# A change to a kernel

A Trainium2 kernel in Tile. Each change is traced through the code before it is run; then its result is given, and at the end why.

## The inputs

From the reference program:

~~~python
D_MODEL = 1024
BATCH = 1
SEQ = 256
DEPTH = 2
GRID_W = 64
CTX_LEN = 256
D_MIX = D_MODEL
BRANCH = D_MIX // 4
HEAD_DIM = 64
BRANCH_HEADS = BRANCH // HEAD_DIM
SSD_HEADS = BRANCH_HEADS
SSD_GROUPS = 2
SSD_STATE = 128
SSD_BC = SSD_GROUPS * SSD_STATE
SSD_CONV = 5
SSD_CONV_CH = BRANCH + 2 * SSD_BC
SSD_CHUNK = 2 * GRID_W
GM_CHUNK = 2 * GRID_W
GM_HEADS = BRANCH_HEADS
GM_HEAD_DIM = BRANCH // GM_HEADS
SC_CONV = 3
CF_CONV = 31
D_FF = 2816
N_EXPERTS = 8
TOP_K = 2
E_FF = 3584
N_DENSE = (DEPTH + 1) // 2
N_MOE = DEPTH // 2
IN_WIDTHS = (SSD_CONV_CH, 2 * SSD_HEADS, BRANCH, 2 * BRANCH, 3 * BRANCH, 2 * BRANCH)
IN_COLS = sum(IN_WIDTHS)
IN_SPLITS = tuple(int(s) for s in np.cumsum(IN_WIDTHS)[:-1])
SSD_CTX_COLS = SSD_CONV_CH + 2 * SSD_HEADS
kernel_name = 'hybrid_ssd_gmlp_conv_moe_dit'
~~~

The reference program's inputs, by name, type and shape:

~~~text
x: float32 [1, 256, 1024]
c: float32 [1, 1024]
ctx: float32 [1, 256, 1024]
c_ctx: float32 [1024]
mod_w: float32 [2, 1024, 6144]
mod_b: float32 [2, 6144]
norm1_g: float32 [2, 1024]
norm2_g: float32 [2, 1024]
w_in: float32 [2, 1024, 2824]
w_out: float32 [2, 1024, 1024]
ssd_conv_w: float32 [2, 5, 768]
ssd_conv_b: float32 [2, 768]
ssd_dt_bias: float32 [2, 2, 4]
ssd_a_log: float32 [2, 2, 4]
ssd_d: float32 [2, 4]
ssd_norm_g: float32 [2, 256]
gm_norm_g: float32 [2, 256]
gm_norm_b: float32 [2, 256]
gm_ws: float32 [2, 4, 128, 128]
gm_bs: float32 [2, 4, 128]
sc_conv_w: float32 [2, 3, 256]
cf_conv_w: float32 [2, 31, 256]
cf_conv_b: float32 [2, 256]
cf_norm_g: float32 [2, 256]
cf_norm_b: float32 [2, 256]
ffn_w1: float32 [1, 1024, 2816]
ffn_w3: float32 [1, 1024, 2816]
ffn_w2: float32 [1, 2816, 1024]
moe_router: float32 [1, 1024, 8]
moe_w1: float32 [1, 8, 1024, 3584]
moe_w3: float32 [1, 8, 1024, 3584]
moe_w2: float32 [1, 8, 3584, 1024]
final_norm_g: float32 [1024]
~~~

## The kernel

This version passes the check below. Parts that the changes do not touch are left out, as marked.

~~~python
from contextlib import ExitStack
import numpy as np
import concourse.bass as bass
import concourse.tile as tile
from concourse import mybir
from concourse.masks import make_identity
F32 = mybir.dt.float32
F32R = mybir.dt.float32r
BF16 = mybir.dt.bfloat16
I32 = mybir.dt.int32
AF = mybir.ActivationFunctionType
ALU = mybir.AluOpType
AX = mybir.AxisListType
PSUM = bass.MemoryType.PSUM
D = 1024
KB = 8
NEG = -1.0e30
DFF_CH = 11
EFF_CH = 7
NE = 8
CAP = 128
_P = {}
# ... lines 23 to 28 left out
NPAR = _n
_XBC, _DT, _Z, _U, _V, _GB, _GC, _XI, _CA, _CG = 0, 768, 776, 1032, 1288, 1544, 1800, 2056, 2312, 2568
WIN_UNITS = {"cf0": (_CA, _CG), "cf1": (_CA + 128, _CG + 128), "xs": (_XBC, _XBC + 128),
             "B": (_XBC + 256, _XBC + 384), "C": (_XBC + 512, _XBC + 640), "u": (_U, _U + 128),
             "z": (_Z, _Z + 128), "sc0": (_GC, _XI), "sc1": (_GB, _GC + 128), "sc2": (_XI + 128, _GB + 128)}
WIN_ORDER = list(WIN_UNITS)
MIX_ORDER = (4, 5, 0, 1, 2, 3, 6, 7)
K_CF, K_GM, K_SC, K_SSD = 6, 4, 0, 2
class Net:
    def __init__(self, tc, d, dump=None):
        self.tc, self.nc, self.d = tc, tc.nc, d
        self.dump = dump or {}
        self.uid = 0
        self.late, self.late1, self.npe = 800, 400, 15
        self.ahead = 5000
        self.sp, self.nt1, self.ndg = (6000, 6000), 6, 3
        self.order = ("vdt xbc cf z sc gm cf_end", "vdt cf xbc z sc gm cf_end")
        self.pins = (False, False)
        self.nraw, self.rpri = 10, 8000
        self.gstep, self.gfrom = 1, 1
        self.g, self.rowp, self.gb4 = {}, 8000, (1, 2)
        self.kact, self.nnorm = [(1, 4, 7)] * 3, 0
        self.mpin = 2
        self.mdve, self.dlate = (1, 1, 1), 0
        self.f1, self.ff = 2, [0] + [3] * 9 + [0]
    def nm(self, s):
        self.uid += 1
        return f"{s}_{self.uid}"
    def dbg(self, key, src):
        if key in self.dump:
            self.nc.sync.dma_start(self.d[self.dump[key]], src)
    def t2(self, shape=(128, 512), dt=F32, tag="t2"):
        return self.T.tile(list(shape), dt, tag=tag, name=self.nm(tag))
    def b4(self, shape=(128, 1024)):
        return self.T.tile(list(shape), F32, tag="b4", name=self.nm("b4"))
    def bank(self, shape=(128, 512), tag="mm"):
        return self.ps.tile(list(shape), F32, tag=tag, name=self.nm(tag))
    def small(self, n, tag):
        return self.S.tile([128, n], F32, tag=tag, name=self.nm(tag))
    def load_raw(self, src, n=2048, tag="raw"):
        if tag == "raw":
            pool, bufs = self.R[self.nload % len(self.R)]
            self.nload += 1
        else:
            pool, bufs = self.W, 1
        raw = pool.tile([128, self.wcols if tag == "raw" else n], F32, tag=tag, name=self.nm(tag), bufs=bufs)
        self.nc.sync.dma_start(raw[:, :n], src)
        return raw
    def split_unit(self, src, n=2048):
        if self.pre:
            return self.pre.pop(0)
        with self.tc.high_priority(offset=self.ahead):
            return self.split(self.load_raw(src, n), n, self.W)
    def split(self, raw, n, pool):
        nc = self.nc
        h, parts, wd = n // 2, [], 1056 if pool is self.W1 else 1024
        for j in range(2):
            s1 = pool.tile([128, wd], F32R, tag="s1", name=self.nm("s1"), bufs=4)
            s2 = pool.tile([128, wd], F32R, tag="s2", name=self.nm("s2"), bufs=4)
            r = raw[:, h * j:h * j + h]
            nc.scalar.copy(s1[:, :h], r)
            nc.vector.tensor_tensor(s2[:, :h], r, s1[:, :h].bitcast(F32), op=ALU.subtract)
            parts.append((s1, s2))
        def cols(a, b):
            s1, s2 = parts[a // h]
            return s1[:, a % h:a % h + b - a], s2[:, a % h:a % h + b - a]
        return cols
    def mm3(self, out, a, b, first, last):
        mm = self.nc.tensor.matmul
        mm(out, a[0], b[0], start=first, stop=False)
        mm(out, a[0], b[1], start=False, stop=False)
        mm(out, a[1], b[0], start=False, stop=last)
    def constants(self, tmp):
        nc, C = self.nc, self.C
        self.ident = C.tile([128, 128], F32, name="ident")
        make_identity(nc, self.ident)
        ones = C.tile([128, 128], F32, name="ones")
        nc.vector.memset(ones, 1.0)
        self.ones = ones
        zer = tmp.tile([128, 128], F32, name="zer")
        nc.vector.memset(zer, 0.0)
        C1 = self.C1
        def tri(name, src, fill, pattern, mult, op, C=C1):
            t = C.tile([128, 128], F32, name=name)
            nc.gpsimd.affine_select(out=t, in_=src, compare_op=op, fill=fill, base=0,
                                    pattern=[[pattern, 128]], channel_multiplier=mult)
            return t
# ... lines 116 to 118 left out
        self.mskf, self.mskb, self.identb = (C1.tile([128, 128], BF16, name=n) for n in ("mskf", "mskb", "identb"))
# ... lines 120 to 122 left out
        self.mhalf = C.tile([128, 4], F32, name="mhalf")
        nc.vector.memset(self.mhalf, -0.5)
    def par(self, l):
        p = self.C1.tile([128, NPAR], F32, tag="par", name=self.nm("par"))
        self.nc.scalar.dma_start(p, self.d["par"][l])
        return {k: p[:, a:b] for k, (a, b) in _P.items()}
    def rsqrt(self, out, var, eps, n, scale=1.0):
        self.nc.vector.tensor_scalar(out, var, scale, eps, op0=ALU.mult, op1=ALU.add)
        self.nc.gpsimd.tensor_tensor(out, out, self.mhalf[:, :n], op=ALU.pow)
    def mod_bank(self, l, b):
# ... lines 133 to 138 left out
        for k in range(8):
            if l == 0 and b == 0 and k < 6:
                if k % 2 == 0:
                    two = (self.XM if k == 4 else self.X).tile([128, 2, 2048], F32, tag=("X1", "X2", "mix")[k // 2],
                                                                name=self.nm("mraw"))
                raw = two[:, k % 2]
                nc.sync.dma_start(raw, self.d["mod_w"][l, b, k])
            else:
                raw = self.load_raw(self.d["mod_w"][l, b, k], tag="raw" if l == 0 and b == 0 and k == 7 else "mraw")
            for g in range(4):
                m = nc.tensor.matmul(ps[32 * g:32 * g + 32, :], self.cs[:, k], raw[:, 512 * g:512 * g + 512],
                                     start=False, stop=(k == 7), tile_position=(0, 32 * g))
                if g == 0 and self.pin:
                    self.tc.keep_in_program_order(m)
            yield
        self.mod_row(b, ps)
        yield
    def mod_bank_dve(self, b):
# ... lines 157 to 159 left out
        for v in vs:
            acc[v] = [self.F.tile([128, 1024], F32, tag=f"ma{j}", name=self.nm("ma"), bufs=1) for j in range(2)] if v == 0 \
                else [self.b4() for j in range(2)]
        for k in range(8):
            raw = self.load_raw(self.d["mod_w"][1, b, k], tag="mraw")
            with self.tc.high_priority(offset=-self.dlate):
                for v in vs:
                    c = self.cs[:, k, v:v + 1]
                    for j in range(2):
                        w = raw[:, 1024 * j:1024 * j + 1024]
                        if k == 0:
                            m = nc.vector.tensor_scalar(acc[v][j], w, c, None, op0=ALU.mult)
                        else:
                            m = nc.vector.scalar_tensor_tensor(acc[v][j], w, c, acc[v][j], op0=ALU.mult, op1=ALU.add)
                        if self.mpin > 1 or (self.mpin == 1 and k == 0):
                            self.tc.keep_in_program_order(m)
            yield
# ... lines 177 to 183 left out
                nc.tensor.matmul(o, self.sel[:, v], acc[v][g // 2][:, 512 * (g % 2):512 * (g % 2) + 512],
                                 start=False, stop=(v == vs[-1]), tile_position=(0, 32 * g))
        self.mod_row(b, ps)
        yield
    def mod_row(self, b, ps):
        nc = self.nc
        row = (self.C if b == 2 else self.C1).tile([128, 512], F32, tag=f"mrow{b}", name=self.nm("mrow"))
        nc.scalar.copy(row, ps)
        gs = ((0, 1, 2, 3), (2, 3), (0, 1))[b]
        pt = self.bank((128, 4, 128), tag="mod")
        for q in range(4):
            nc.tensor.transpose(pt[:, q], row[:, 128 * q:128 * q + 128], self.ident)
        for g in gs:
            i = 2 * b + g // 2
            nc.vector.tensor_copy(self.modc_next[:, i, :, 4 * (g % 2):4 * (g % 2) + 4],
                                  pt[:, :, 32 * g:32 * g + 2].rearrange("p q v -> p v q"))
        self.mrow_next[b] = row
    def gate(self, row, g0, v):
        out = self.b4()
        for j in range(2):
            r = 32 * (g0 + j) + v
            ps = self.bank(tag="mod")
            self.nc.tensor.matmul(ps, self.ident[:, r:r + 1].to_broadcast([128, 128]), row, start=True, stop=True)
            self.nc.scalar.copy(out[:, 512 * j:512 * j + 512], ps)
        return out
    def mod_coef(self, ng, i_sc, tag):
        A = (self.C if tag == "A2" else self.C1).tile([128, 2, 8], F32, tag=tag, name=self.nm(tag))
        self.nc.vector.scalar_tensor_tensor(A, self.modc[:, i_sc], 1.0, ng[:, None, :].to_broadcast([128, 2, 8]),
                                            op0=ALU.add, op1=ALU.mult)
        return A
    def sq(self, ss, t, q, src):
        self.nc.scalar.activation(self.t2()[:, :src.shape[1]], src, AF.Square, accum_out=ss[:, t, q:q + 1])
    def rms(self, ss, t):
        r = self.small(1, "rstd")
        self.nc.vector.tensor_reduce(r, ss[:, t], axis=AX.X, op=ALU.add)
        self.rsqrt(r, r, 1e-6, 1, scale=1.0 / D)
        return r
    def rms_diag(self, ss, t):
        if t == 2:
            self.gt = self.b4() if self.nnorm in self.gb4 else self.t2()
        self.g[t] = self.gt[:, 128 * t:128 * t + 128]
        self.nc.vector.tensor_scalar(self.g[t], self.ident, self.rms(ss, t), None, op0=ALU.mult)
    def norm_mod(self, rows, A, i_sh):
        nc = self.nc
        X1 = self.X.tile([128, 8, 512], F32R, tag="X1", name=self.nm("X1"))
        X2 = self.X.tile([128, 8, 512], F32R, tag="X2", name=self.nm("X2"))
        kact = self.kact[self.nnorm]
        self.nnorm += 1
        for v in (1, 0):
            s = slice(256 * v, 256 * v + 256)
            for k in range(8):
                pt = self.bank((128, 256))
                for j in range(2):
                    nc.tensor.matmul(pt[:, 128 * j:128 * j + 128], rows[2 * v + j][:, 128 * k:128 * k + 128], self.g[2 * v + j],
                                     start=True, stop=True)
                h = self.t2((128, 256), tag="t1")
                sh, sc = self.modc[:, i_sh, v, k:k + 1], A[:, v, k:k + 1]
                nc.scalar.activation(X1[:, k, s], pt, AF.Identity, bias=sh, scale=sc)
# ... lines 242 to 247 left out
    def proj_cm(self, w, blk, X, s):
        ps = self.bank()
        for k in range(8):
            c = 256 * k + 128 * blk
            self.mm3(ps[:, s], w(c, c + 128), (X[0][:, k, s], X[1][:, k, s]), k == 0, k == 7)
        return ps
    def proj_tm(self, w, n, X, t):
        ps = self.bank()
        ts = slice(128 * t, 128 * t + 128)
        for k in range(8):
            self.mm3(ps[:, :n], (X[0][:, k, ts], X[1][:, k, ts]), w(n * k, n * k + n), k == 0, k == 7)
        return ps
    def win_unit(self, l, name):
        return self.split_unit(self.d["w_in"][l, WIN_ORDER.index(name)])
    def seqs(self, ap, n):
        return ap.rearrange("p (s t) -> p s t", t=256)[:, :n]
    def conv(self, acc, src, w, bias, n, centre=True, skip=()):
# ... lines 265 to 277 left out
    def centre(self, acc, src, w, bias, n):
        c = w.shape[1] // 2
        if bias is None:
            self.nc.scalar.activation(self.seqs(acc, n), self.seqs(src, n), AF.Copy, scale=w[:, c:c + 1])
        else:
            self.nc.scalar.activation(self.seqs(acc, n), self.seqs(src, n), AF.Identity, scale=w[:, c:c + 1], bias=bias)
    def layer_norm(self, out, src, n):
        nc = self.nc
        mv = self.small(8, "mv").rearrange("p (t c) -> p t c", c=2)
        for j in range(n):
            st = self.small(6, "bn")
            nc.vector.bn_stats(st, src[j])
            nc.vector.bn_aggr(mv[:, j], st)
        r = self.small(4, "rstd4")
        self.rsqrt(r[:, :n], mv[:, :n, 1], 1e-5, n)
        for j in range(n):
            nc.vector.tensor_scalar(out[j], src[j], mv[:, j, 0:1], r[:, j:j + 1], op0=ALU.subtract, op1=ALU.mult)
    def mixer(self, l, X, p, fill):
        nc = self.nc
        full = l == 0
        nt = 4 if full else 2
        ns = nt // 2
        NT = 128 * nt
        sx = slice(0, NT)
        mix = self.XM.tile([128, 8, 512], F32, tag="mix", name=self.nm("mix"))
        st = dict(l=l, X=X, p=p, mix=mix, nt=nt, ns=ns, sx=sx, fill=fill)
        for part in self.order[l].split():
            getattr(self, "mx_" + part)(st)
        return mix
    def mx_vdt(self, st):
        nc, p, nt = self.nc, st["p"], st["nt"]
        w = self.split_unit(self.d["w_vdt"][st["l"]], 2112)
        v = st["v"] = self.b4((128, 4, 256))
        dtr = self.small(32, "dtr").rearrange("p (t c) -> p t c", c=8)
        for t in (2, 3, 0, 1):
# ... lines 313 to 317 left out
        with self.tc.high_priority(offset=self.sp[st["l"]]):
            self.ssd_dt(dtr, p)
            if st["ns"] == 1:
                st["E"] = {(t, r): self.ssd_decay(t, r, self.M.tile([128, 4, 128], F32, tag="E", name=self.nm("E")))
                           for t in range(nt) for r in range(2)}
        st["fill"](self.f1 if st["l"] else 2)
    def mx_xbc(self, st):
        nc, p, ns, l = self.nc, st["p"], st["ns"], st["l"]
        bc = st["bc"] = self.M.tile([128, 2, 512], F32, tag="bc", name=self.nm("bc"))
        cc = st["cc"] = self.M.tile([128, 2, 256 * ns], F32, tag="cc", name=self.nm("cc"))
        xbc = [self.t2(), self.t2()] + [bc[:, j] for j in range(2)] + [cc[:, j] for j in range(2)]
        for i, name in enumerate(("xs", "B", "C")):
            w = self.win_unit(l, name)
            n2 = 2 if name != "C" else ns
            for j in range(2):
                b = 2 * i + j
                s = slice(0, 256 * n2)
                ps = self.proj_cm(w, j, st["X"], s)
                raw, acc = self.t2(), self.t2()
                cw, cb = p["xw"][:, 5 * b:5 * b + 5], p["xb"][:, b:b + 1]
                nc.scalar.copy(raw[:, s], ps[:, s])
                self.centre(acc, ps, cw, cb, n2)
                self.conv(acc, raw, cw, cb, n2, centre=False)
                nc.scalar.activation(xbc[b][:, s], acc[:, s], AF.Silu)
            st["fill"](self.f1 if st["l"] else 2)
        with self.tc.high_priority(offset=self.sp[l]):
            self.ssd_states(xbc, p, ns)
    def mx_cf(self, st):
        nc, p, ns, sx, l = self.nc, st["p"], st["ns"], st["sx"], st["l"]
        NT = 256 * ns
        st["cv"] = cvs = []
        for j in range(2):
# ... lines 350 to 352 left out
            sg, ga = self.t2(), self.M.tile([128, NT], F32, tag="ga", name=self.nm("ga"))
            nc.scalar.activation(sg[:, sx], cg[:, sx], AF.Sigmoid)
            nc.vector.tensor_tensor(ga, ca[:, sx], sg[:, sx], op=ALU.mult)
            cv = self.M.tile([128, NT], F32, tag="cv", name=self.nm("cv"))
            cw, cb = p["cfw"][:, 31 * j:31 * j + 31], p["cfb"][:, j:j + 1]
            pe = [] if l == 0 else [t for t in range(31) if t != 15][:self.npe]
            if pe:
                ps = self.bank((128, 256), tag="sm")
                for i, t in enumerate([15] + pe):
                    o = t - 15
                    lo, hi = max(0, -o), 256 - max(0, o)
                    dg = self.M.tile([128, 128], F32, tag="dg", name=self.nm("dg"))
                    nc.scalar.activation(dg, self.ident, AF.Copy, scale=cw[:, t:t + 1])
                    nc.tensor.matmul(ps[:, lo:hi], dg, ga[:, lo + o:hi + o], start=(i == 0), stop=(i == len(pe)))
                nc.scalar.activation(cv, ps, AF.Identity, bias=cb)
                with self.tc.high_priority(offset=-self.late1):
# ... lines 369 to 374 left out
    def mx_z(self, st):
        nc, nt = self.nc, st["nt"]
        w = self.win_unit(st["l"], "z")
        zs = st["zs"] = self.b4((128, 4, 256))
        for t in range(nt):
            ps = self.proj_tm(w, 256, st["X"], t)
            nc.scalar.activation(zs[:, t], ps[:, :256], AF.Silu)
        st["fill"](self.f1 if st["l"] else 2)
        with self.tc.high_priority(offset=self.sp[st["l"]]):
            self.ssd_y(st)
    def mx_sc(self, st):
        nc, p, ns, sx, mix = self.nc, st["p"], st["ns"], st["sx"], st["mix"]
        gcs, accs = [None] * 2, [None] * 2
        if ns == 1:
            own = self.b4((128, 4, 256))
        tile = lambda i: own[:, i] if ns == 1 else self.t2()
        plan = {"sc0": (("gc", 0), ("xi", 0)), "sc1": (("gb", 0), ("gc", 1)), "sc2": (("xi", 1), ("gb", 1))}
        for name, blocks in plan.items():
# ... lines 393 to 405 left out
    def mx_gm(self, st):
        nc, p, nt, sx, mix, v = self.nc, st["p"], st["nt"], st["sx"], st["mix"], st["v"]
        w = self.win_unit(st["l"], "u")
        u = self.b4((128, 2, 512))
        for t in range(nt):
            nc.scalar.activation(v[:, t], v[:, t], AF.Gelu_apprx_tanh)
# ... lines 412 to 418 left out
        for j in range(2):
            ps = self.bank((128, 4, 128))
            for t in range(nt):
                for hh in range(2):
                    h = 2 * j + hh
                    nc.tensor.matmul(ps[64 * hh:64 * hh + 64, t], v[:, t, 64 * h:64 * h + 64],
                                     p["ws"][:, 128 * h:128 * h + 128], start=True, stop=True,
                                     tile_position=(0, 64 * hh))
            sb = self.t2((128, 4, 128))
            nc.vector.tensor_tensor(sb[:, :nt], ps[:, :nt],
                                    p["bs"][:, 128 * j:128 * j + 128][:, None, :].to_broadcast([128, nt, 128]),
# ... lines 430 to 432 left out
    def mx_cf_end(self, st):
        nc, p, nt, sx = self.nc, st["p"], st["nt"], st["sx"]
        cn = []
        for t in range(nt):
            pt = self.bank()
            for j in range(2):
                nc.tensor.transpose(pt[:, 128 * j:128 * j + 128], st["cv"][j][:, 128 * t:128 * t + 128], self.ident)
            c = self.t2((128, 256), tag="t1")
            nc.scalar.copy(c, pt[:, :256])
            cn.append(c)
# ... lines 443 to 449 left out
    def ssd_dt(self, dtr, p):
        nc = self.nc
        S = lambda tag: self.small(32, tag).rearrange("p (t c) -> p t c", c=8)
        e, z, q, s, dt = S("d_e"), S("d_z"), S("d_q"), S("d_s"), S("d_dt")
        V = nc.vector
# ... lines 455 to 483 left out
    def ssd_states(self, xbc, p, ns):
# ... lines 485 to 487 left out
        for t in order:
            pt = self.bank((128, 4, 128), tag="sm")
            for b in range(4):
                nc.tensor.transpose(pt[:, b], xbc[b][:, 128 * t:128 * t + 128], self.ident)
            xs = self.t2((128, 4, 64), tag="t1")
            tokb = tb[t] = self.t2((128, 2, 128), tag="t1")
            nc.scalar.copy(xs.rearrange("p h c -> p (h c)"), pt[:, 0:2].rearrange("p b c -> p (b c)"))
            nc.scalar.copy(tokb, pt[:, 2:4])
            if t < 2 * ns:
                xdt = self.M.tile([128, 2, 4, 64], F32, tag="xdt", name=self.nm("xdt"))
            else:
                xdt = self.t2((128, 2, 4, 64))
            dt = self.dt[:, t].rearrange("p (r h) -> p r h", r=2)
            de = self.de[:, t].rearrange("p (r h) -> p r h", r=2)
            nc.vector.tensor_tensor(xdt, xs[:, None].to_broadcast([128, 2, 4, 64]),
                                    dt[:, :, :, None].to_broadcast([128, 2, 4, 64]), op=ALU.mult)
            xdd = xd[t] = self.t2((128, 2, 4, 64))
            nc.vector.tensor_tensor(xdd, xdt, de[:, :, :, None].to_broadcast([128, 2, 4, 64]), op=ALU.mult)
            if t < 2 * ns:
                self.dx[t] = self.M.tile([128, 4, 64], F32, tag="dx", name=self.nm("dx"))
                nc.vector.tensor_tensor(self.dx[t], xs, p["sd"][:, :, None].to_broadcast([128, 4, 64]), op=ALU.mult)
            self.xdt[t] = xdt
        for t in order:
# ... lines 511 to 513 left out
            s = st[t] = self.M.tile([128, 2, 4, 64], F32, tag="st", name=self.nm("st"))
            for r in range(2):
                nc.scalar.copy(s[:, r].rearrange("p (g h) c -> p g h c", g=2), ps[:, :, r])
        def step(ent, t, r):
            for h in range(4):
                nc.vector.scalar_tensor_tensor(st[t][:, r, h], ent[:, h], self.cd[:, t, 4 * r + h:4 * r + h + 1],
                                               st[t][:, r, h], op0=ALU.mult, op1=ALU.add)
            return st[t][:, r]
# ... lines 522 to 530 left out
    def ssd_decay(self, t, r, E):
        nc = self.nc
        pf = self.bank((128, 4, 128), tag="sm")
        for h in range(4):
            c = 4 * r + h
            nc.tensor.matmul(pf[:, h], self.dta[:, t, c:c + 1].to_broadcast([128, 128]),
                             self.U if r == 0 else self.L, start=True, stop=False)
            nc.tensor.matmul(pf[:, h], self.identb, self.mskf if r == 0 else self.mskb, start=False, stop=True)
        for h in range(4):
            c = 4 * r + h
            nc.scalar.activation(E[:, h], pf[:, h], AF.Exp, bias=self.nf[:, t, c:c + 1])
        return E
    def ssd_y(self, st):
# ... lines 544 to 547 left out
        def inner(t):
# ... lines 549 to 553 left out
            for r in range(2):
                E = st["E"][t, r] if "E" in st else self.ssd_decay(t, r, self.t2((128, 4, 128)))
# ... lines 556 to 559 left out
            for h in range(4):
                for r in range(2):
                    nc.tensor.matmul(py[:, h], Ms[r][:, h], self.xdt[t][:, r, h], start=(r == 0), stop=(r == 1))
            y = self.t2((128, 4, 64), tag="t1")
            nc.vector.tensor_tensor(y, self.dx[t], py, op=ALU.add)
            ys.append(y)
        def outer(t):
            ts = slice(128 * t, 128 * t + 128)
            y = ys[t]
            rs = [r for r in range(2) if self.ent[t, r] is not None]
            po = self.bank((128, 2, 4, 64), tag="sm")
            for r in rs:
                for g in range(2):
                    nc.tensor.matmul(po[:, r, 2 * g:2 * g + 2], cc[:, g, ts], self.ent[t, r][:, 2 * g:2 * g + 2],
                                     start=True, stop=True)
            off = self.t2((128, 2, 4, 64))
            r0, nr = rs[0], len(rs)
            ef = self.ef[:, t].rearrange("p (r h) -> p r h", r=2)
            nc.vector.tensor_tensor(off[:, r0:r0 + nr], po[:, r0:r0 + nr],
# ... lines 579 to 582 left out
            nc.vector.tensor_tensor(yf, yf, zs[:, t], op=ALU.mult)
            junk = self.t2((128, 256), tag="t1")
            nc.scalar.activation(junk, yf, AF.Square, accum_out=ss[:, t:t + 1])
        if ns == 1:
# ... lines 587 to 602 left out
    def out_proj(self, l, mix, gates, tts, ss, begin=None, done=None):
        nc = self.nc
        n = len(tts)
        s = slice(0, 128 * n)
        X1 = self.X.tile([128, 8, 512], F32R, tag="X1", name=self.nm("X1"))
        if n == 4:
            X2 = self.X.tile([128, 8, 512], F32R, tag="X2", name=self.nm("X2"))
# ... lines 610 to 616 left out
        for cb in range(4):
            w = self.split_unit(self.d["w_out"][l, cb])
            c = slice(256 * cb, 256 * cb + 256)
            for t in tts:
                ps = self.proj_tm(w, 256, (X1, X2), t)
                with self.tc.high_priority(offset=self.rowp if cb == 3 else 0):
                    self.add_gated(t, c, ps[:, :256], gates[t // 2])
                    self.sq(ss, t, cb, self.res[t][:, c])
                    if cb == 3 and not done:
                        self.rms_diag(ss, t)
                if done:
                    done(cb, t)
    def add_gated(self, t, c, src, gate):
        nc = self.nc
        tmp = self.t2((128, 512), tag="t2")[:, :c.stop - c.start]
        nc.vector.tensor_tensor(tmp, src, gate[:, c], op=ALU.mult)
        nc.vector.tensor_tensor(self.res[t][:, c], self.res[t][:, c], tmp, op=ALU.add)
    def ffn(self, X, acc, gates, ss, fill):
# ... lines 635 to 661 left out
        for c in range(DFF_CH):
            if c == DFF_CH - 1:
                second(c - 1, prev)
            G1 = self.F.tile([128, 2, 512], F32R, tag="G1", name=self.nm("G1"))
            G2 = self.F.tile([128, 2, 512], F32R, tag="G2", name=self.nm("G2"))
            w1 = self.split_unit(self.d["f_w1"][c])
            w3 = self.split_unit(self.d["f_w3"][c])
            for b in range(2):
                s = self.t2()
                for hs in (slice(256, 512), slice(0, 256)) if c == 0 else (sx,):
                    p1 = self.proj_cm(w1, b, X, hs)
                    nc.scalar.activation(s[:, hs], p1[:, hs], AF.Silu)
                    p3 = self.proj_cm(w3, b, X, hs)
                    nc.vector.tensor_tensor(s[:, hs], s[:, hs], p3[:, hs], op=ALU.mult)
                nc.scalar.copy(G1[:, b], s)
                nc.vector.tensor_tensor(G2[:, b], s, G1[:, b].bitcast(F32), op=ALU.subtract)
            if prev is not None and c < DFF_CH - 1:
                second(c - 1, prev)
            prev = (G1, G2)
            fill(self.ff[c])
        second(DFF_CH - 1, prev)
    def route(self):
        nc, E = self.nc, self.E
        V = nc.vector
        T = lambda nm, *sh: E.tile([128, 2, 8, *sh], F32, name=nm)
        lg, sel, oh1, oh2 = self.lg, T("sel"), T("oh1"), T("oh2")
        tie = T("tie")
        big = E.tile([128, 3, 2, 8, 8], F32, tag="Y1", name="big", bufs=1)
        low, gt, ge = (big[:, i] for i in range(3))
        nc.gpsimd.iota(tie, pattern=[[0, 2], [-1, 8]], base=8, channel_multiplier=0, allow_small_or_imprecise_dtypes=True)
        nc.gpsimd.iota(low, pattern=[[0, 2], [1, 8], [-1, 8]], base=0, channel_multiplier=0,
                       allow_small_or_imprecise_dtypes=True)
        V.tensor_scalar(low, low, 0.0, None, op0=ALU.is_gt)
        rank = T("rank")
        mine = lg[:, :, :, None].to_broadcast([128, 2, 8, 8])
        for t in range(2):
            mine = lg[:, t, :, None].to_broadcast([128, 8, 8])
            other = lg[:, t, None, :].to_broadcast([128, 8, 8])
            V.tensor_tensor(gt[:, t], other, mine, op=ALU.is_gt)
            V.tensor_tensor(ge[:, t], other, mine, op=ALU.is_equal)
        V.tensor_tensor(ge, ge, low, op=ALU.mult)
        V.tensor_tensor(gt, gt, ge, op=ALU.add)
        V.tensor_reduce(rank, gt, axis=AX.X, op=ALU.add)
        V.tensor_scalar(sel, rank, 1.5, None, op0=ALU.is_lt)
        m = E.tile([128, 4, 2], F32, name="mx")
        pr = E.tile([128, 2, 2], F32, name="pr")
        comb, tmp = T("comb"), T("tmp")
        bc = lambda a: a[:, :, None].to_broadcast([128, 2, 8])
        def weights():
            V.tensor_scalar(oh1, rank, 0.5, None, op0=ALU.is_lt)
# ... lines 712 to 732 left out
        pos = E.tile([128, 3, 8], F32, name="pos")
        V.tensor_copy(pos, pp)
        iot = E.tile([128, 128], F32, name="iot")
        nc.gpsimd.iota(iot, pattern=[[1, 128]], base=0, channel_multiplier=0, allow_small_or_imprecise_dtypes=True)
        self.comb, self.sel, self.pos, self.iot, self.tie, self.tmp = comb, sel, pos, iot, tie, tmp
        cnt = E.tile([128, 1], F32, name="cnt")
        V.tensor_reduce(cnt, pos[:, 2], axis=AX.X, op=ALU.max)
        cnti = E.tile([128, 1], I32, name="cnti")
# ... lines 741 to 743 left out
    def one_hot(self, P, pos, sel):
        for t in range(2):
            self.nc.vector.tensor_scalar(P[:, t], self.iot, pos[:, t], sel[:, t], op0=ALU.is_equal, op1=ALU.mult)
    def gather(self, Ps, XEs, PTs):
        nc = self.nc
        n = len(XEs)
        for k in range(8):
            pg = self.bank((128, n, 128), tag="sm")
            for s, H in enumerate(self.H):
                for t in range(2):
                    nc.tensor.matmul(pg, H[:, t, 128 * k:128 * k + 128], Ps[:, t], start=(s == t == 0), stop=(s == t == 1))
            A, sh = self.mA[:, k:k + 1], self.msh[:, k:k + 1]
            h = self.t2((128, n, 128))
            nc.vector.tensor_scalar(h, pg, A, sh, op0=ALU.mult, op1=ALU.add)
            for i in range(n):
                x = XEs[i][:, 0, k]
                nc.scalar.activation(x, pg[:, i], AF.Identity, bias=sh, scale=A)
                nc.vector.tensor_tensor(XEs[i][:, 1, k], h[:, i], x.bitcast(F32), op=ALU.subtract)
            yield
        for i in range(n):
            pt = self.bank((128, 2, 128), tag="sm")
            for t in range(2):
                nc.tensor.transpose(pt[:, t], Ps[:, t, i].bitcast(F32), self.ident)
            nc.scalar.copy(PTs[i], pt)
    def xe_tile(self):
        return self.E.tile([128, 2, 8, 128], F32R, tag="XE", name=self.nm("XE"), bufs=3)
    def pt_tile(self):
        return self.E.tile([128, 2, 128], F32R, tag="PT", name=self.nm("PT"), bufs=3)
    def moe_first(self, src, XE, c, aside=lambda: None):
        nc = self.nc
        hs = []
        for name in ("m_w1", "m_w3"):
            ps = self.bank(tag="mm")
            for kh in range(2):
                w = self.split_unit(src(name, c, kh))
                for kk in range(4):
                    k = 4 * kh + kk
                    self.mm3(ps, (XE[:, 0, k], XE[:, 1, k]), w(512 * kk, 512 * kk + 512), k == 0, k == 7)
                aside()
            hs.append(ps)
        g = self.t2()
        nc.scalar.activation(g, hs[0], AF.Silu)
        nc.vector.tensor_tensor(g, g, hs[1], op=ALU.mult)
        return g
    def moe_second(self, src, c, g, y):
        nc, E = self.nc, self.E
        pt = self.bank((128, 4, 128), tag="sm")
        for j in range(4):
            nc.tensor.transpose(pt[:, j], g[:, 128 * j:128 * j + 128], self.ident)
        G1 = E.tile([128, 4, 128], F32R, tag="G1", name=self.nm("G1"), bufs=2)
        G2 = E.tile([128, 4, 128], F32R, tag="G2", name=self.nm("G2"), bufs=2)
        nc.scalar.copy(G1, pt)
        nc.vector.tensor_tensor(G2, pt, G1.bitcast(F32), op=ALU.subtract)
        for hb in range(2):
            w = self.split_unit(src("m_w2", c, hb))
            for b in range(2):
                j = 2 * hb + b
                for hf in range(2):
                    o = 1024 * b + 512 * hf
                    self.mm3(y[hf], (G1[:, j], G2[:, j]), w(o, o + 512), c == 0 and j == 0, c == EFF_CH - 1 and j == 3)
    def scatter(self, PT, y, cmb):
        nc, E = self.nc, self.E
        Y1 = E.tile([128, 1024], F32R, tag="Y1", name=self.nm("Y1"), bufs=1)
        Y2 = E.tile([128, 1024], F32R, tag="Y2", name=self.nm("Y2"), bufs=1)
        for hf in range(2):
            s = slice(512 * hf, 512 * hf + 512)
            yg = self.t2()
            nc.vector.tensor_tensor(yg, y[hf], self.g2[:, s], op=ALU.mult)
            nc.scalar.copy(Y1[:, s], yg)
            nc.vector.tensor_tensor(Y2[:, s], yg, Y1[:, s].bitcast(F32), op=ALU.subtract)
        yield
        for t in range(2):
            for hf in range(2):
                s = slice(512 * hf, 512 * hf + 512)
                ps = self.bank(tag="mm")
                nc.tensor.matmul(ps, PT[:, t], Y1[:, s], start=True, stop=False)
                nc.tensor.matmul(ps, PT[:, t], Y2[:, s], start=False, stop=True)
                a = self.res[t][:, s]
                nc.vector.scalar_tensor_tensor(a, ps, cmb[:, t], a, op0=ALU.mult, op1=ALU.add)
    def ys(self):
        return [self.bank(tag=f"y{hf}") for hf in range(2)]
    def moe(self):
        nc, E = self.nc, self.E
        XE, PT = {}, {}
        def gather(e0):
            P = E.tile([128, 2, 2, 128], F32R, tag="P", name=self.nm("P"), bufs=1)
            for i in range(2):
                e = e0 + i
                self.one_hot(P[:, :, i], self.pos[:, :, e:e + 1], self.sel[:, :, e:e + 1])
                XE[e], PT[e] = self.xe_tile(), self.pt_tile()
            yield from self.gather(P, [XE[e0], XE[e0 + 1]], [PT[e0], PT[e0 + 1]])
        def run(gen, n=1000):
            for _ in range(n):
                if next(gen, self) is self:
                    break
        pend, side, late = None, iter(()), iter(())
        run(gather(0))
        self.weights()
        for e in range(NE):
            src = lambda name, c, i, e=e: self.d[name][e, c, i]
            for c in range(EFF_CH):
                if e == 0 and c == 2:
                    self.g2 = self.gate(self.mrow[2], 2, 0)
                    self.fg = self.b4()
                    nc.scalar.dma_start(self.fg, self.d["fng"])
                g = self.moe_first(src, XE[e], c, lambda: run(side, self.gstep))
                run(late)
                if pend is not None:
                    late = self.moe_finish(*pend, PT)
                    run(late, 1)
                if c == 0:
                    y = self.ys()
                pend = (e, src, c, g, y)
                if c == self.gfrom and e % 2 == 1 and e + 1 < NE:
                    side = gather(e + 1)
        run(self.moe_finish(*pend, PT))
    def moe_finish(self, e, src, c, g, y, PT):
        self.moe_second(src, c, g, y)
        if c == EFF_CH - 1:
            yield from self.scatter(PT[e], y, self.comb[:, :, e:e + 1])
    def moe_rest(self):
        nc, E, V = self.nc, self.E, self.nc.vector
        cur = E.tile([128, 1], F32, name="cur")
        V.memset(cur, 8.0)
        self.final()
        with self.tc.If(self.most > CAP):
            with self.tc.For_i(0, NE, 1) as e:
                oh = E.tile([128, 2, 8], F32, tag="r_oh", name="r_oh")
                V.tensor_scalar(oh, self.tie, cur, None, op0=ALU.is_equal)
                got = []
                for name, a in (("pos", self.pos[:, :2]), ("sel", self.sel), ("comb", self.comb)):
                    q = self.tmp
                    r = E.tile([128, 2, 1], F32, tag="r_" + name, name="r_" + name)
# ... lines 877 to 881 left out
                P = E.tile([128, 2, 1, 128], F32R, tag="P", name="r_P", bufs=1)
                self.one_hot(P[:, :, 0], pos, sel)
                XE, PT = self.xe_tile(), self.pt_tile()
                for _ in self.gather(P, [XE], [PT]):
                    pass
                src = lambda name, c, i: self.d[name][bass.ds(e, 1), c, i].rearrange("a p c -> (a p) c")
                y = self.ys()
                for c in range(EFF_CH):
                    g = self.moe_first(src, XE, c)
                    self.moe_second(src, c, g, y)
                for _ in self.scatter(PT, y, cmb):
# ... lines 893 to 895 left out
    def run(self):
        tc, nc, d = self.tc, self.nc, self.d
        with ExitStack() as ex:
            pool = lambda name, bufs=1, **kw: ex.enter_context(tc.tile_pool(name=name, bufs=bufs, **kw))
            self.C = pool("const")
            self.S = pool("small", 2)
            self.rt = self.C.tile([128, 8, 8], F32, name="rt")
            with ExitStack() as er:
                with ExitStack() as e1:
                    self.C1 = e1.enter_context(tc.tile_pool(name="const1", bufs=1))
                    self.cs = self.C1.tile([128, 8, 32], F32, name="cs")
                    self.modb = self.C1.tile([32, 512], F32, name="modb")
                    with tc.tile_pool(name="ctmp", bufs=1, reuse_waits="tile") as tmp:
                        cs_raw = tmp.tile([128, 8, 32], F32, name="cs_raw")
                        nc.sync.dma_start(cs_raw, d["cc"])
                        nc.sync.dma_start(self.modb, d["mod_b"])
                        nc.sync.dma_start(self.rt, d["router"])
                        nc.scalar.activation(self.cs, cs_raw, AF.Silu)
                        self.constants(tmp)
                    self.phase1(e1, er)
                with ExitStack() as e2:
                    self.phase2(e2)
    def mods(self, l):
        self.modc_next = self.C.tile([128, 6, 2, 8], F32, tag="modc", name=self.nm("modc"), bufs=2)
        self.mrow_next = {}
        for b in range(3):
            yield from self.mod_bank_dve(b) if l and self.mdve[b] else self.mod_bank(l, b)
    def phase1(self, ex, er):
        tc, nc, d = self.tc, self.nc, self.d
        pool = lambda name, bufs=1, **kw: ex.enter_context(tc.tile_pool(name=name, bufs=bufs, reuse_waits="tile", **kw))
        ps = pool("psum", 1, space=PSUM)
        n_ps = {"mm": 4, "sm": 3, "mod": 1}
        self.bank = lambda shape=(128, 512), tag="mm": ps.tile(list(shape), F32, tag=tag, name=self.nm(tag),
                                                               bufs=n_ps[tag])
        self.W = self.W1 = pool("weights")
        self.R, self.nload = [(self.W, 2)], 0
        self.wcols, self.pre = 2112, []
        self.T = _Bufs(pool("tmp"), {"t2": 8, "b4": 4, "t1": self.nt1})
        self.X = pool("X")
        xm = ExitStack()
        self.XM = xm.enter_context(tc.tile_pool(name="XM", bufs=1, reuse_waits="tile"))
        gen = [None]
        def fill(n):
            for _ in range(n):
                if gen[0] is not None:
                    try:
                        next(gen[0])
                    except StopIteration:
                        gen[0] = None
        x4 = [self.b4() for _ in range(4)]
        src = [(d["x"] if t < 2 else d["ctx"])[128 * (t % 2):128 * (t % 2) + 128] for t in range(4)]
        ss = self.small(8, "ss2").rearrange("p (t c) -> p t c", c=2)
        for t in (2, 3, 0, 1):
            nc.sync.dma_start(x4[t], src[t])
            for q in range(2):
                self.sq(ss, t, q, x4[t][:, 512 * q:512 * q + 512])
# ... lines 952 to 955 left out
        for l in range(2):
            full = l == 0
            self.pin = self.pins[l]
            p = self.par(l)
            self.modc, self.mrow = self.modc_next, self.mrow_next
            A1 = self.mod_coef(p["n1g"], 1, "A1")
            if not full:
                x4 = self.res
            X = self.norm_mod(x4, A1, 0)
# ... lines 965 to 969 left out
            with tc.tile_pool(name=f"mix{l}", bufs=1, reuse_waits="tile") as mp:
                self.M = _Bufs(mp, {"cv": 2, "ga": 2, "xdt": 4 if full else 2, "dx": 4 if full else 2, "st": 4, "dg": self.ndg, "E": 4})
                mix = self.mixer(l, X, p, fill)
                self.dbg(f"mix{l}", mix if full else mix[:, :, :256])
            fill(100)
            if full:
                rx = er.enter_context(tc.tile_pool(name="resx", bufs=1, side="right", reuse_waits="tile"))
                er2 = ExitStack()
                rc = er2.enter_context(tc.tile_pool(name="resc", bufs=1, side="right", reuse_waits="tile"))
                self.res = [(rx if t < 2 else rc).tile([128, 1024], F32, name=f"res{t}") for t in range(4)]
                for t in range(4):
                    nc.sync.dma_start(self.res[t], src[t])
            A2 = self.mod_coef(p["n2g"], 4, "A2")
            gates = [self.gate(self.mrow[1], 0, v) for v in range(2 if full else 1)]
            ss = self.small(16, "ss4").rearrange("p (t c) -> p t c", c=4)
            if full:
# ... lines 986 to 990 left out
            if full:
                X = self.norm_mod(self.res, A2, 3)
                ss = self.small(8, "ss2").rearrange("p (t c) -> p t c", c=2)
                with tc.tile_pool(name="ffn", bufs=2, reuse_waits="tile") as self.F:
                    acc = self.XM.tile([128, 4, 1024], F32, tag="mix", name="facc")
                    mrow2 = self.mrow[2]
                    gates = [self.gate(mrow2, 2, v) for v in range(2)]
                    self.sel = self.F.tile([128, 2, 32], F32, name="sel", bufs=1)
                    nc.vector.memset(self.sel, 0.0)
# ... lines 1000 to 1005 left out
    def last_proj(self, l, mix, gates, A2, ss, xm, er):
        tc, nc, C = self.tc, self.nc, self.C
        RA, shR = C.tile([128, 8, 8], F32, name="RA"), C.tile([128, 8], F32, name="shR")
        self.lg = C.tile([128, 2, 8], F32, name="lg")
# ... lines 1010 to 1016 left out
        def begin():
            xm.close()
            pool = lambda name: er.enter_context(tc.tile_pool(name=name, bufs=1, side="right", reuse_waits="tile"))
            hp, self.W2 = pool("H"), pool("weights2")
            self.H = [hp.tile([128, 2, 1024], F32R, name=f"H{i}") for i in range(2)]
        def done(cb, t):
            pt = self.bank((128, 2, 128), tag=("sm", "mod")[t])
            for j in range(2):
                c = 256 * cb + 128 * j
                nc.tensor.transpose(pt[:, j], self.res[t][:, c:c + 128], self.ident)
            xT = self.t2((128, 2, 128), tag="t1")
            nc.scalar.copy(xT, pt)
            for j in range(2):
                k = 2 * cb + j
                nc.tensor.matmul(lgp[t], xT[:, j], RA[:, k], start=(k == 0), stop=(k == 7))
            if cb == 0 and t == 1:
                two = self.X.tile([128, 2, 2048], F32, tag="X2", name="first")
                self.first = []
                for kh in range(2):
                    nc.sync.dma_start(two[:, kh], self.d["m_w1"][0, 0, kh])
                    self.first.append(self.split(two[:, kh], 2048, self.W2))
        self.out_proj(l, mix, gates, [0, 1], ss, begin, done)
        H1, H2 = self.H
        with tc.high_priority(offset=self.rpri):
            for t in range(2):
                r = self.rms(ss, t)
                nc.vector.scalar_tensor_tensor(self.lg[:, t], lgp[t], r, shR, op0=ALU.mult, op1=ALU.add)
                for j in range(2):
                    s, h = slice(512 * j, 512 * j + 512), self.t2()
                    nc.scalar.activation(H1[:, t, s], self.res[t][:, s], AF.Copy, scale=r)
                    nc.vector.tensor_scalar(h, self.res[t][:, s], r, None, op0=ALU.mult)
                    nc.vector.tensor_tensor(H2[:, t, s], h, H1[:, t, s].bitcast(F32), op=ALU.subtract)
        self.mA, self.msh = A2[:, 0], sh
    def phase2(self, ex):
        tc, nc, d = self.tc, self.nc, self.d
        pool = lambda name, bufs=1, **kw: ex.enter_context(tc.tile_pool(name=name, bufs=bufs, reuse_waits="tile", **kw))
        ps = pool("psum2", 1, space=PSUM)
        n_ps = {"mm": 4, "sm": 2, "y0": 1, "y1": 1}
        self.bank = lambda shape=(128, 512), tag="mm": ps.tile(list(shape), F32, tag=tag if tag != "mod" else "mm",
                                                               name=self.nm(tag), bufs=n_ps.get(tag, 4))
        self.R, self.nload = [(pool(f"raw{i}"), 1) for i in range(self.nraw)], 0
        self.E = pool("moe")
        self.W = self.W2
        self.wcols, self.pre = 2048, self.first
        self.T = _Bufs(self.E, {"t2": 4, "b4": 2})
        with tc.high_priority(offset=self.rpri):
            self.route()
        self.moe()
        self.moe_rest()
    def final(self):
        nc = self.nc
        ss = self.small(8, "ss2").rearrange("p (t c) -> p t c", c=2)
        for t in range(2):
            for hf in range(2):
                self.sq(ss, t, hf, self.res[t][:, 512 * hf:512 * hf + 512])
            r = self.rms(ss, t)
            out = self.E.tile([128, 1024], F32, tag=f"Y{t + 1}", name=self.nm("out"), bufs=1)
            for hf in range(2):
                s = slice(512 * hf, 512 * hf + 512)
                o = out[:, s]
                nc.vector.scalar_tensor_tensor(o, self.res[t][:, s], r, self.fg[:, s], op0=ALU.mult, op1=ALU.mult)
                nc.sync.dma_start(self.d["out"][128 * t:128 * t + 128, s], o)
class _Bufs:
    def __init__(self, pool, bufs):
        self.pool, self.bufs = pool, bufs
    def tile(self, shape, dt, tag, name):
        return self.pool.tile(shape, dt, tag=tag, name=name, bufs=self.bufs.get(tag, 1))
def layout(inputs):
    f = {k: np.asarray(v) for k, v in inputs.items()}
    dt = f["x"].dtype
    cont = np.ascontiguousarray
    a = {"x": cont(f["x"][0]), "ctx": cont(f["ctx"][0])}
    cc = np.zeros((128, 8, 32), dt)
    cc[:, :, 0] = f["c"][0].reshape(8, 128).T
# ... lines 1091 to 1096 left out
    def km(w):
        return w.reshape(w.shape[0], 8, 128, w.shape[2]).transpose(0, 2, 1, 3)
# ... lines 1099 to 1114 left out
    def cols(w, n):
        return w.reshape(2, n, 128).transpose(0, 2, 1)
    def taps(w, n):
        return w.reshape(2, w.shape[1], n, 128).transpose(0, 3, 2, 1).reshape(2, 128, -1)
    def rep(w):
        w = w.reshape(2, 1, -1)
        return np.broadcast_to(w, (2, 128, w.shape[2]))
# ... lines 1122 to 1130 left out
def kernel(**inputs):
# ... lines 1132 to 1136 left out
    for k, v in arrays.items():
        d[k[3:-5]] = nc.dram_tensor(k, v.shape, mybir.dt.from_np(v.dtype), kind="ExternalInput").ap()
    d["out"] = nc.dram_tensor("out_0_dram", (256, 1024), F32, kind="ExternalOutput").ap()
# ... lines 1140 to 1144 left out
~~~

## The check

Each version is built for the chip and then run in the instruction-level simulator with its race detector on. The run must end, and the outputs must be finite and agree with the reference within bounds. A version can fail by a data race, a semaphore race, a deadlock, NaN or inf, wrong values, a read of memory that it has not written, or a refusal by the build. The simulator fills memory that was never written with NaN and refuses most reads of bytes that still belong to an earlier tile. Tile gives a tile its slot at its first write; tiles of one tag take their slots in the order in which the code first writes them, while other ready work may be reordered; a deadlock over slots is found when the kernel is built. The race detector takes semaphore waits and drains, with what follows from them, as order. Queue order serves between TensorE's matmuls and transposes, except in the row-tile case below; on another engine it does not order a compute instruction's write after an earlier compute instruction's read, whatever the distance. It also counts as data races, when nothing orders them, two engines on one PSUM bank and 32-partition quadrant, reads included; two matmuls from different row tiles of one tiling mode into one bank and quadrant; and two Pool instructions in which different Q7 cores both read or both write the same 16 partitions, the cores being counted from each operand's start partition. A wait on an engine's compute instruction covers its earlier compute instructions. Most reads of SBUF or PSUM bytes last written under another tensor's name are refused, padding included.

## Change 1, to the kernel above

~~~diff
--- before.py
+++ after.py
@@ -45,7 +45,7 @@
         self.order = ("vdt xbc cf z sc gm cf_end", "vdt cf xbc z sc gm cf_end")
         self.pins = (False, False)
         self.nraw, self.rpri = 10, 8000
-        self.gstep, self.gfrom = 1, 1
+        self.gstep, self.gfrom, self.nonce, self.opos = 1, 1, 3, 10
         self.g, self.rowp, self.gb4 = {}, 8000, (1, 2)
         self.kact, self.nnorm = [(1, 4, 7)] * 3, 0
         self.mpin = 2
@@ -67,6 +67,10 @@
         return self.S.tile([128, n], F32, tag=tag, name=self.nm(tag))
     def load_raw(self, src, n=2048, tag="raw"):
         if tag == "raw":
+            if self.nload == self.opos and self.once:
+                raw = self.once.pop(0)
+                self.nc.sync.dma_start(raw, src)
+                return raw
             pool, bufs = self.R[self.nload % len(self.R)]
             self.nload += 1
         else:
@@ -198,8 +202,8 @@
             nc.vector.tensor_copy(self.modc_next[:, i, :, 4 * (g % 2):4 * (g % 2) + 4],
                                   pt[:, :, 32 * g:32 * g + 2].rearrange("p q v -> p v q"))
         self.mrow_next[b] = row
-    def gate(self, row, g0, v):
-        out = self.b4()
+    def gate(self, row, g0, v, out=None):
+        out = self.b4() if out is None else out
         for j in range(2):
             r = 32 * (g0 + j) + v
             ps = self.bank(tag="mod")
@@ -686,7 +690,7 @@
         T = lambda nm, *sh: E.tile([128, 2, 8, *sh], F32, name=nm)
         lg, sel, oh1, oh2 = self.lg, T("sel"), T("oh1"), T("oh2")
         tie = T("tie")
-        big = E.tile([128, 3, 2, 8, 8], F32, tag="Y1", name="big", bufs=1)
+        big = E.tile([128, 3, 2, 8, 8], F32, tag="P", name="big", bufs=1)
         low, gt, ge = (big[:, i] for i in range(3))
         nc.gpsimd.iota(tie, pattern=[[0, 2], [-1, 8]], base=8, channel_multiplier=0, allow_small_or_imprecise_dtypes=True)
         nc.gpsimd.iota(low, pattern=[[0, 2], [1, 8], [-1, 8]], base=0, channel_multiplier=0,
@@ -766,7 +770,7 @@
                 nc.tensor.transpose(pt[:, t], Ps[:, t, i].bitcast(F32), self.ident)
             nc.scalar.copy(PTs[i], pt)
     def xe_tile(self):
-        return self.E.tile([128, 2, 8, 128], F32R, tag="XE", name=self.nm("XE"), bufs=3)
+        return self.XP.tile([128, 2, 8, 128], F32R, tag="XE", name=self.nm("XE"), bufs=3)
     def pt_tile(self):
         return self.E.tile([128, 2, 128], F32R, tag="PT", name=self.nm("PT"), bufs=3)
     def moe_first(self, src, XE, c, aside=lambda: None):
@@ -803,8 +807,8 @@
                     self.mm3(y[hf], (G1[:, j], G2[:, j]), w(o, o + 512), c == 0 and j == 0, c == EFF_CH - 1 and j == 3)
     def scatter(self, PT, y, cmb):
         nc, E = self.nc, self.E
-        Y1 = E.tile([128, 1024], F32R, tag="Y1", name=self.nm("Y1"), bufs=1)
-        Y2 = E.tile([128, 1024], F32R, tag="Y2", name=self.nm("Y2"), bufs=1)
+        Y = self.O.tile([128, 2, 1024], F32R, tag="Y", name=self.nm("Y"))
+        Y1, Y2 = Y[:, 0], Y[:, 1]
         for hf in range(2):
             s = slice(512 * hf, 512 * hf + 512)
             yg = self.t2()
@@ -842,9 +846,9 @@
         for e in range(NE):
             src = lambda name, c, i, e=e: self.d[name][e, c, i]
             for c in range(EFF_CH):
-                if e == 0 and c == 2:
-                    self.g2 = self.gate(self.mrow[2], 2, 0)
-                    self.fg = self.b4()
+                if e == 0 and c == 4:
+                    gf = self.O.tile([128, 2, 1024], F32, tag="gf", name="gf")
+                    self.g2, self.fg = self.gate(self.mrow[2], 2, 0, gf[:, 0]), gf[:, 1]
                     nc.scalar.dma_start(self.fg, self.d["fng"])
                 g = self.moe_first(src, XE[e], c, lambda: run(side, self.gstep))
                 run(late)
@@ -929,7 +933,7 @@
                                                                bufs=n_ps[tag])
         self.W = self.W1 = pool("weights")
         self.R, self.nload = [(self.W, 2)], 0
-        self.wcols, self.pre = 2112, []
+        self.wcols, self.pre, self.once = 2112, [], []
         self.T = _Bufs(pool("tmp"), {"t2": 8, "b4": 4, "t1": self.nt1})
         self.X = pool("X")
         xm = ExitStack()
@@ -1055,10 +1059,12 @@
         self.bank = lambda shape=(128, 512), tag="mm": ps.tile(list(shape), F32, tag=tag if tag != "mod" else "mm",
                                                                name=self.nm(tag), bufs=n_ps.get(tag, 4))
         self.R, self.nload = [(pool(f"raw{i}"), 1) for i in range(self.nraw)], 0
-        self.E = pool("moe")
+        self.E, self.XP, self.O = pool("moe"), pool("xe"), pool("out")
+        once = lambda p, tag, bufs: p.tile([128, 2048], F32, tag=tag, name=self.nm("once"), bufs=bufs)
+        self.once = [once(*a) for a in ((self.O, "gf", 1), (self.O, "Y", 1), (self.XP, "XE", 3))][:self.nonce]
         self.W = self.W2
         self.wcols, self.pre = 2048, self.first
-        self.T = _Bufs(self.E, {"t2": 4, "b4": 2})
+        self.T = _Bufs(self.E, {"t2": 4})
         with tc.high_priority(offset=self.rpri):
             self.route()
         self.moe()
@@ -1066,11 +1072,12 @@
     def final(self):
         nc = self.nc
         ss = self.small(8, "ss2").rearrange("p (t c) -> p t c", c=2)
+        both = self.O.tile([128, 2, 1024], F32, tag="Y", name=self.nm("out"))
         for t in range(2):
             for hf in range(2):
                 self.sq(ss, t, hf, self.res[t][:, 512 * hf:512 * hf + 512])
             r = self.rms(ss, t)
-            out = self.E.tile([128, 1024], F32, tag=f"Y{t + 1}", name=self.nm("out"), bufs=1)
+            out = both[:, t]
             for hf in range(2):
                 s = slice(512 * hf, 512 * hf + 512)
                 o = out[:, s]
~~~

### Trace

1. Hunks in order.
- `__init__`: adds `nonce = 3`, `opos = 10`.
- `load_raw`: at `nload == opos`, pops a tile from `self.once` and loads into it; `nload` is not advanced.
- `gate`: optional `out`.
- `route`: `big` moves from tag "Y1" to tag "P" of pool `E`, `bufs=1`.
- `xe_tile`: tag "XE" moves to the new pool `XP`, `bufs=3`.
- `scatter`: `Y1`, `Y2` become halves of one tile, tag "Y", pool `O`.
- `moe`: `g2`, `fg` become halves of `gf` (tag "gf", pool `O`), made at `c == 4` instead of 2.
- `phase1`: `once = []`.
- `phase2`: pools "xe" and "out"; three [128, 2048] F32 `once` tiles on tags gf, Y, XE; "b4" leaves `T`.
- `final`: one tile `both`, tag "Y".

2. Load count in phase 2. `nload` starts at 0 and `self.pre` holds two split units (`kh` 0 and 1 of `m_w1[0, 0]`). `moe_finish` is a generator; `run(late, 1)` runs the whole of `moe_second`, two loads.
- e=0, c=0: `m_w1` takes both `pre` entries, `m_w3` loads twice: `nload` 2. `pend` is None.
- c=1: four loads, 6; `moe_second(0)`, 8.
- c=2: `m_w1` kh 0 and 1: 10. `m_w3` kh 0: `once[0]` (gf). `m_w3` kh 1: `once[1]` (Y). `moe_second(1)` hb 0: `once[2]` (XE). hb 1: `once` is empty, `R[10 % 10]`, `nload` 11.
- After that `nload` exceeds 10 and the list is empty, also inside `For_i`.
Every such call has `n = 2048`, so `dma_start(raw, src)` fills the whole tile and `split` reads columns 0:1024 and 1024:2048. In phase 1 `nload` can reach 10, but `and self.once` is false on `[]`.

3. Tag "gf", one slot. First writes in code order: `once[0]` at c=2, `gf` at c=4. `once[0]` is released after the four instructions of `split`. These need `s1`/`s2` slots (`bufs=4`), freed by matmuls written earlier in the code. The old position c=2 would have put `gf` first, held until `final`; at c=4 it comes second. `gf` writers: two ScalarE copies out of `bank(tag="mod")`, mapped to "mm", and one DMA into `gf[:, 1]`. Could a gate bank hold an "mm" slot that the release needs? The four slots serve `m_w1`/`m_w3` banks in code order, and the gate banks come after those of c=3. The split of `once[0]` needs only matmuls of c≤2, so no cycle forms.

4. Tag "Y", one slot. Order: `once[1]` (e=0, c=2), the `Y` of each scatter, `both`, then inside the `If` the loop's `Y`. The first scatter is for (e=0, c=6), traced at e=1, c=0, long after the split of `once[1]`. Each `Y` is released after its eight scatter matmuls, traced before the next `Y`: for e=0 to 6 by `run(late)` at the next chunk, for e=7 by `run(self.moe_finish(*pend, PT))`. `both` is released by its four output DMAs, traced before `tc.If`. A further `final` in the omitted lines 893 to 895 would make its own `both`; those lines are not printed. All sizes are 8 KiB per partition: 2048·4 and 2·1024·4.

5. Tag "XE", three slots. First writes: `run(gather(0))` writes `XE[0]` and `XE[1]` (slots 1, 2). `once[2]` is created before them but first written at c=2, and a slot comes at the first write, so it takes slot 3. `gather(2)` starts at `c == gfrom`, e=1; `XE[2]` and `XE[3]` are first written at e=1, c=2, first `aside()`. By then `once[2]` is split and `XE[0]` has had its last read at e=0, c=6. Live: 1, 2, 3, three slots. At e=3: `XE[3]` live, `XE[4]`, `XE[5]` take the slots of 1 and 2. At e=5: 5, 6, 7. The `once[2]` load needs no release of an earlier `XE` tile, so it can take its slot as soon as the two earlier first writes are placed.

6. Does reuse of these slots race or read stale bytes? The DMA into `once[k]` is the first use for gf and Y, in pools opened with `reuse_waits="tile"` like the raw pools, over space of phase 1. Each later tile's first write depends on the release of the earlier tile, which follows all its accessors. Coverage under the new name:
- `gf[:, 0]`: columns 0:512 and 512:1024 by `gate`; `gf[:, 1]` whole by the `fng` DMA. First read of `g2` is in the scatter at e=1, of `fg` in `final`.
- `Y[:, 0]`, `Y[:, 1]`: both `hf` halves written before `yield`; `Y2` reads `Y1[:, s]` after the copy.
- `XE`: `[:, 0, k]` and `[:, 1, k]` for k 0 to 7; eight yields against four asides per chunk, done by e=1, c=3, the transposes at c=4, before e=2.
- `both[:, t][:, s]`: each written immediately before its DMA.
No read lacks a writer.

7. Tag "P", one slot. `big` is 3·2·8·8·4 = 1536 bytes, `P` is 2·2·128·4 = 2048; the slot takes the larger. `big` is first written by `iota(low)`; its last printed read is `tensor_reduce(rank, gt)`. `P` is first written by `one_hot`, which reads `sel`, itself computed from `rank`. So the release precedes the write by data flow. The danger is `weights()`, traced after `run(gather(0))`: a read of `low`, `gt` or `ge` there would hold the slot until it is done, a deadlock if that read depended on `P`. Its printed line reads `rank` into `oh1`; lines 712 to 732 are left out. The printed tiles `m`, `pr`, `comb`, `tmp` are separate allocations.

8. Operands. ScalarE copy PSUM to `gf[:, 0][:, 512j:...]`, F32, SBUF. Matmul moving operand `Y[:, 0][:, s]`, F32R, 512 contiguous columns, 128 partitions, byte offsets multiples of 2048. VectorE ops keep one PSUM input at most and SBUF inputs starting at partition 0. F32 and F32R tiles share a tag only as successive tiles, each written under its own name. The `fng` DMA has a contiguous 4 KiB row per partition. No Pool instruction is added or reordered against another; `iota(low)` only changes address. PSUM use stays 4+2+1+1 = 8 banks.

9. Space. Removed from `E`: Y1 4, Y2 4, b4 2×4, XE 24 = 40 KiB. Added: "out" 16, "xe" 24 = 40 KiB. The total is unchanged. "b4" in phase 2: the printed callers were `gate` and `fg`, both redirected; an omitted caller would get `bufs` 1 from `.get(tag, 1)`.

10. Neighbours. The ScalarE `fng` DMA and gate copies wait on the gf slot, whose release needs ScalarE copies of c=2. The DMA's input is ready early, but the slot is given in first-write order, so they are placed after `once[0]` is released. On the SP queue, the three `once` loads follow ten raw loads and need only free slots; `once[2]` behind `XE[1]` depends on routing, which needs no phase 2 load.

11. Weighing. No printed line gives a cycle, an unwritten read or an illegal operand. The riskiest new access is the load into `once[2]`, created before but written after `XE[0]` and `XE[1]`; `bufs=3` with allocation at first write closes it. Next is `gf`, closed by `c == 4` lying after the pop at c=2. Residual risk is a slot deadlock through omitted lines of `weights`. The forecast is a pass.

Verdict before the run: it passes the check (chance of passing: 80 in 100).

### Result

The version passed the check.

## Why change 1 passed

A near version deadlocked:

~~~text
DeadlockException: Deadlock detected!
Tile raw_1362_7873 (needed by I-7874, InstDMACopy from kernel.py::79) is waiting for a slot of tag 'raw' of pool 'raw0' (bufs=1); all of that tag's slots are held by raw_1304_7637.
Tile raw_1371_7907 (needed by I-7908, InstDMACopy from kernel.py::79) is waiting for a slot of tag 'raw' of pool 'raw1' (bufs=1); all of that tag's slots are held by raw_1310_7660.
Tile raw_1376_7929 (needed by I-7930, InstDMACopy from kernel.py::79) is waiting for a slot of tag 'raw' of pool 'raw2' (bufs=1); all of that tag's slots are held by raw_1315_7682.
[cut]
~~~

From that version to this one:

~~~diff
--- before.py
+++ after.py
@@ -46,5 +46,5 @@
         self.pins = (False, False)
         self.nraw, self.rpri = 10, 8000
-        self.gstep, self.gfrom, self.nonce = 1, 1, 3
+        self.gstep, self.gfrom, self.nonce, self.opos = 1, 1, 3, 10
         self.g, self.rowp, self.gb4 = {}, 8000, (1, 2)
         self.kact, self.nnorm = [(1, 4, 7)] * 3, 0
@@ -68,5 +68,5 @@
     def load_raw(self, src, n=2048, tag="raw"):
         if tag == "raw":
-            if self.nload == len(self.R) and self.once:
+            if self.nload == self.opos and self.once:
                 raw = self.once.pop(0)
                 self.nc.sync.dma_start(raw, src)
@@ -847,5 +847,5 @@
             src = lambda name, c, i, e=e: self.d[name][e, c, i]
             for c in range(EFF_CH):
-                if e == 0 and c == 2:
+                if e == 0 and c == 4:
                     gf = self.O.tile([128, 2, 1024], F32, tag="gf", name="gf")
                     self.g2, self.fg = self.gate(self.mrow[2], 2, 0, gf[:, 0]), gf[:, 1]
~~~

The weakest place is tag "gf" of pool `out`, which has one slot and two tiles: `once[0]` and `gf`. The rule comes from the check as stated: a tile gets its slot at its first write, and tiles of one tag are first written in code order.

`nload` reaches 10 after the two `m_w1` loads of e=0, c=2 (2 + 4 + 2 + 2), so `once[0]` is loaded inside `moe_first` of c=2. The line `if e == 0 and c == 4:` places `gf` after that load. `once[0]` is released once `split` has read it, and `gf` then takes the slot.

The near version had `c == 2`, where the `gf` block stands before `moe_first`. `gf` took the slot first, and its readers are `self.g2` in `scatter` and `self.fg` in `final`. These need the matmuls fed by `once[0]`, whose load waits for that same slot.

The printed part of the message names only `raw` tiles waiting in `raw0`, `raw1` and `raw2`, not the pair. They are likely downstream: splits after the stalled unit cannot get `s1`/`s2` slots, so those raw tiles are never released.

The passing kernel also had `c == 2`, but `g2` and `fg` came from `b4()` with two slots and no other printed tenant. The result is a simulator pass only.

On a chip. No chip run of this version is shown, and a pass in the simulator leaves that open.

The trace in hindsight. The forecast was right. Step 3 decided it: `once[0]` first written at c=2, `gf` at c=4, with the remark that c=2 would put `gf` first and hold it until `final`. The near version's deadlock agrees. The load count of step 2 recounts correctly. Steps 4, 7 and 9 rested on left-out lines of `moe_rest`, `weights` and any further `b4` caller, and step 6 assumed what `reuse_waits="tile"` orders. The pass settles, for the check, that `big` on tag "P" forms no slot cycle with `weights` and that the space fits.

To carry over. When a short-lived tile borrows the single slot of a tag whose other tile lives to the end of the kernel, count the loop trips to find which is first written in code order. The borrower must come first if the long-lived tile's readers depend on it.
